# A change to a kernel

A Trainium2 kernel in Tile for eight cores. Each change is traced through the code before it is run; then its result is given, and at the end why.

## The inputs

From the reference program:

~~~python
D_MODEL = 1024
BATCH = 1
SEQ = 256
DEPTH = 2
N_MIXERS = 2
N_HEADS = 16
HEAD_DIM = D_MODEL // N_HEADS
MOBA_BLOCK = 256
MOBA_TOPK = 3
Q_CHUNK = 64
CONV_WIDTH = 31
D_FF = 2816
N_SUB = 3
N_ATTN = (DEPTH + 1) // 2
N_CONV = DEPTH // 2
EPS = 1e-6
kernel_name = "moba_conformer_conv_hybrid_adaln"
_drawn_inputs = setup_float32
def setup_float32(seed: int = 0) -> dict:
    key = jax.random.key(0)
    ks = jax.random.split(key, 24)
    D = D_MODEL
    nrm = lambda k, shape, fan_in: jax.random.normal(k, shape, jnp.float32) * (fan_in ** -0.5)
    small = lambda k, shape, s: jax.random.normal(k, shape, jnp.float32) * s
    return {
        "x": jax.random.normal(ks[0], (BATCH, SEQ, D), jnp.float32),
        "c": jax.random.normal(ks[1], (BATCH, D), jnp.float32),
        "norm_g": 1.0 + small(ks[2], (DEPTH, N_SUB, D), 0.02),
        "ada_w": nrm(ks[3], (DEPTH, D, N_SUB * 3 * D), D),
        "ada_b": small(ks[4], (DEPTH, N_SUB * 3 * D), 0.02),
        "ffn_w_in": nrm(ks[5], (DEPTH, 2, D, 2 * D_FF), D),
        "ffn_w_out": nrm(ks[6], (DEPTH, 2, D_FF, D), D_FF),
        "attn_w_qkv": nrm(ks[7], (N_ATTN, D, 3 * N_HEADS * HEAD_DIM), D),
        "attn_g_q": 1.0 + small(ks[8], (N_ATTN, HEAD_DIM), 0.02),
        "attn_g_k": 1.0 + small(ks[9], (N_ATTN, HEAD_DIM), 0.02),
        "attn_w_o": nrm(ks[10], (N_ATTN, N_HEADS * HEAD_DIM, D), N_HEADS * HEAD_DIM),
        "conv_w_pw1": nrm(ks[11], (N_CONV, D, 2 * D), D),
        "conv_b_pw1": small(ks[12], (N_CONV, 2 * D), 0.02),
        "conv_w_dw": nrm(ks[13], (N_CONV, CONV_WIDTH, D), CONV_WIDTH),
        "conv_b_dw": small(ks[14], (N_CONV, D), 0.02),
        "conv_ln_g": 1.0 + small(ks[15], (N_CONV, D), 0.02),
        "conv_ln_b": small(ks[16], (N_CONV, D), 0.02),
        "conv_w_pw2": nrm(ks[17], (N_CONV, D, D), D),
        "conv_b_pw2": small(ks[18], (N_CONV, D), 0.02),
    }
def setup_float32(seed=0):
    import zlib
    import numpy as np
    out = dict(_drawn_inputs(seed))
    spreads = {}
    factors = {'norm_g': 3.196,
     'attn_g_q': 8.0,
     'attn_g_k': 8.0,
     'conv_b_pw1': 8.0,
     'conv_b_dw': 6.927,
     'conv_ln_g': 8.0,
     'conv_ln_b': 8.0,
     'conv_b_pw2': 5.934}
    for name, (base, spread) in spreads.items():
        noise = np.random.default_rng([zlib.crc32(name.encode()), seed]).standard_normal(out[name].shape)
        drawn = base * np.exp(spread * noise) if base else spread * noise
        out[name] = __import__('jax').numpy.asarray(drawn.astype(out[name].dtype))
    for name, factor in factors.items():
        out[name] = (out[name] * factor).astype(out[name].dtype)
    return out
def setup_inputs():
    return {k: jnp.asarray(v).astype(jnp.bfloat16) for k, v in setup_float32(0).items()}
~~~

## The kernel

This version passes the check below. Lines that stand in the diff are not repeated here, as marked.

~~~python
import numpy as np
import concourse.bass as bass
from concourse import mybir
BF = mybir.dt.bfloat16
HF = mybir.dt.float16
F32 = mybir.dt.float32
I32 = mybir.dt.int32
ALU = mybir.AluOpType
ACT = mybir.ActivationFunctionType
AX = mybir.AxisListType
# ... lines 11 to 17 stand in the diff
        "ada_w": (None, ALL, None),
        "ffn_w_out": (None, None, ALL, None),
        "attn_w_o": (None, ALL, None),
        "conv_w_pw2": (None, ALL, None),
# ... lines 22 to 27 stand in the diff
    d = (k - 128 - q).astype(np.float32)
    d[d > 0] = -1e30
    slopes = np.array([2.0 ** (-8.0 * (h + 1) / 16) for h in range(16)], np.float32)
    sl = np.repeat(slopes.reshape(8, 1, 2), 128, axis=1).reshape(1024, 2)
    return d, np.ascontiguousarray(sl)
def kernel(tc, ins, outs):
    nc = tc.nc
    V, S, P, T = nc.vector, nc.scalar, nc.gpsimd, nc.tensor
    out = outs[0]
    dist_np, slope_np = alibi_tables()
    dist_d = nc.inline_tensor(dist_np, name="alibi_dist")
    slope_d = nc.inline_tensor(slope_np, name="alibi_slope")
    from contextlib import ExitStack
    with ExitStack() as st:
        W = st.enter_context(tc.sbuf_pool(name="wts", bufs=1))
        X = st.enter_context(tc.sbuf_pool(name="xch", bufs=1))
        K = st.enter_context(tc.sbuf_pool(name="wrk", bufs=2))
        PS = st.enter_context(tc.psum_pool(name="ps", bufs=1))
        def ps_up():
            return PS.tile([128, 512], F32, tag="up", bufs=4, name="ps_up")
# ... lines 48 to 57 stand in the diff
            src = ins["ada_w"][j // 3, :, (j % 3) * 3072:(j % 3) * 3072 + 3072]
            for v in range(3):
                if j == 0:
                    nc.scalar.dma_start(out=t[:, 1024 * v:1024 * v + 1024], in_=src[:, 1024 * v:1024 * v + 1024])
# ... lines 62 to 87 stand in the diff
            d = nc.sync.dma_start(out=out_, in_=in_)
            if len(chain) >= DEPTH:
                tc.add_manual_dep(d.ins, chain[-DEPTH].ins.name,
                                  mybir.DependencyInfo(mybir.DependencyClass.Sync, mybir.DependencyReason.DATA), reason="pace")
            chain.append(d)
        def load_wi(n):
            l, w = n // 2, n % 2
            t = W.tile([128, 8, 2, 352], BF, tag="wi", bufs=3, name=f"wi{n}")
            for kt in range(8):
                src = ins["ffn_w_in"][l, w, kt * 128:(kt + 1) * 128, :].rearrange("p (two f) -> p two f", two=2)
                bulk(t[:, kt], src[:, :, bass.ds(pid * 352, 352)])
# ... lines 99 to 115 stand in the diff
                src = ins["attn_w_qkv"][0, k4 * 256:(k4 + 1) * 256, :].rearrange("(kt p) f -> p kt f", p=128)
                bulk(wqkv[:, 2 * k4:2 * k4 + 2, m, :], src[:, :, bass.ds(pid * 128 + m * 1024, 128)])
        dist = W.tile([128, 256], F32, name="dist")
        bulk(dist[:], dist_d[:])
        wao = W.tile([128, 1024], BF, name="wao")
        bulk(wao[:], ins["attn_w_o"][0])
        load_ada(2)
        load_wi(1)
        load_wo(1)
        load_ada(3)
        load_wi(2)
        load_wo(2)
        load_ada(4)
        wp1 = W.tile([128, 8, 2, 128], BF, name="wp1")
        for k2 in range(2):
            for m in range(2):
                src = ins["conv_w_pw1"][0, k2 * 512:(k2 + 1) * 512, :].rearrange("(kt p) f -> p kt f", p=128)
                bulk(wp1[:, 4 * k2:4 * k2 + 4, m, :], src[:, :, bass.ds(pid * 128 + m * 1024, 128)])
        wp2 = W.tile([128, 1024], BF, name="wp2")
        bulk(wp2[:], ins["conv_w_pw2"][0])
# ... lines 136 to 153 stand in the diff
        rx_c = [X.tile([128, 8, 16], HF, name=f"rx_c{h}") for h in range(2)]
        rx_z = [X.tile([128, 8, 16], HF, name=f"rx_z{h}") for h in range(2)]
        rx_o = [X.tile([128, 1024], BF, name=f"rx_o{h}") for h in range(2)]
# ... lines 157 to 162 stand in the diff
            cc.wait_inc(s, inc, acquire=[dst[:]])
        c_t = W.tile([128, 1], F32, name="c_t")
        S.activation(c_t[:], c_raw[:], ACT.Tanh, scale=0.5)
        c_s = W.tile([128, 1], F32, name="c_s")
        V.tensor_scalar(c_s[:], c_t[:], 0.5, 0.5, ALU.mult, ALU.add)
        c_f = W.tile([128, 1], F32, name="c_f")
        V.tensor_tensor(c_f[:], c_s[:], c_raw[:], ALU.mult)
        c2 = W.tile([128, 2], HF, name="c2")
        V.tensor_copy(c2[:, 0:1], c_f[:])
        V.tensor_tensor(c2[:, 1:2], c_f[:], c2[:, 0:1], ALU.subtract)
        gp, shift, gate = [None] * 6, [None] * 6, [None] * 6
        def mods_send(j):
            pm = ps_s()
            for i in range(24):
                T.matmul(pm[:, 2 * i:2 * i + 2], ada[j][:, 128 * i:128 * i + 128], c2[:], start=True, stop=True)
            ms = K.tile([128, 24], F32, name="msend")
            V.tensor_reduce(ms[:], pm[:, 0:48].rearrange("p (c two) -> p c two", two=2), AX.X, ALU.add)
# ... lines 180 to 193 stand in the diff
            V.tensor_reduce(m[:], rx_m[j][:].rearrange("p r c -> p c r"), AX.X, ALU.add)
            V.tensor_tensor(m[:], m[:], b, ALU.add)
# ... lines 196 to 207 stand in the diff
            return t.rearrange("p (k a) -> p k a", k=8)
        xT = [W.tile([128, 128], F32, name=f"xT{h}") for h in range(2)]
        def load_xT():
# ... lines 211 to 348 stand in the diff
                    T.matmul(po[64 * hh:64 * hh + 64, 0:128], vS[kb][:, 64 * hh:64 * hh + 64], pts[:, hh * nk + kb, :],
# ... lines 350 to 499 stand in the diff
~~~

## The check

Each version is built for the chip and then run in the instruction-level simulator with its race detector on. The run must end, and the outputs must be finite and agree with the reference within bounds. A version can fail by a data race, a semaphore race, a deadlock, NaN or inf, wrong values, a read of memory that it has not written, or a refusal by the build. The simulator fills memory that was never written with NaN and refuses most reads of bytes that still belong to an earlier tile. Tile gives a tile its slot at its first write; tiles of one tag take their slots in the order in which the code first writes them, while other ready work may be reordered; a deadlock over slots is found when the kernel is built. The race detector takes semaphore waits and drains, with what follows from them, as order. Queue order serves between TensorE's matmuls and transposes, except in the row-tile case below; on another engine it does not order a compute instruction's write after an earlier compute instruction's read, whatever the distance. It also counts as data races, when nothing orders them, two engines on one PSUM bank and 32-partition quadrant, reads included; two matmuls from different row tiles of one tiling mode into one bank and quadrant; and two Pool instructions in which different Q7 cores both read or both write the same 16 partitions, the cores being counted from each operand's start partition. A wait on an engine's compute instruction covers its earlier compute instructions. Most reads of SBUF or PSUM bytes last written under another tensor's name are refused, padding included.

## Change 1, to the kernel above

~~~diff
--- before.py
+++ after.py
@@ -11,7 +11,9 @@
 G = [list(range(8))]
 ALL = ("core_a", "core_b", "hbm")
 EPS = 1e-6
+RS_MAGIC, RS_M, RS_N, RS_C = float(0x5F3759DF), -3.334442, 4.997493, 0.37550926
 DEPTH = 3
+MOD_GAP = (0, 8.0, 8.0, 8.0, 8.0, 8.0)
 def input_shard_spec():
     return {
         "c": (None, ALL),
@@ -22,6 +24,21 @@
         "conv_w_dw": (None, None, ALL),
         "conv_b_dw": (None, ALL),
     }
+def merge(chains):
+    ready = [t for t, _ in chains]
+    gens = [g for _, g in chains]
+    live = set(range(len(gens)))
+    free = 0.0
+    while live:
+        i = min(live, key=lambda k: (ready[k], k))
+        t = max(ready[i], free)
+        try:
+            pe, lat = gens[i].send(None)
+        except StopIteration:
+            live.discard(i)
+            continue
+        free = t + pe
+        ready[i] = free + lat
 def alibi_tables():
     q = np.arange(128)[:, None]
     k = np.arange(256)[None, :]
@@ -48,10 +65,13 @@
         def ps_y():
             return PS.tile([128, 512], F32, tag="y", bufs=2, name="ps_y")
         def ps_s():
-            return PS.tile([128, 512], F32, tag="s", bufs=2, name="ps_s")
-        pid = nc.sync.partition_id()
+            return PS.tile([128, 256], F32, tag="s", bufs=2, name="ps_s")
         c_raw = W.tile([128, 1], BF, name="c_raw")
         nc.scalar.dma_start(out=c_raw[:], in_=ins["c"][0, :].rearrange("(p o) -> p o", o=1))
+        st1 = W.tile([128, 128], BF, name="st1")
+        st2 = W.tile([128, 128], BF, name="st2")
+        nc.sync.dma_start(out=st1[0:72, :], in_=ins["ada_b"][0, :].rearrange("(r p) -> r p", p=128))
+        nc.sync.dma_start(out=st1[72:120, :], in_=ins["norm_g"].rearrange("l s (r p) -> (l s r) p", p=128))
         ada = []
         def load_ada(j):
             t = W.tile([128, 3072], BF, tag="ada", bufs=3, name="ada")
@@ -62,26 +82,17 @@
                 else:
                     bulk(t[:, 1024 * v:1024 * v + 1024], src[:, 1024 * v:1024 * v + 1024])
             ada.append(t)
+        load_ada(0)
+        pid = nc.sync.partition_id()
         x_raw = W.tile([32, 1024], BF, name="x_raw")
         for h in range(2):
             nc.sync.dma_start(out=x_raw[16 * h:16 * h + 16, :], in_=ins["x"][0, bass.ds(pid * 16 + 128 * h, 16), :])
-        st1 = W.tile([128, 128], BF, name="st1")
-        st2 = W.tile([128, 128], BF, name="st2")
-        nc.gpsimd.dma_start(out=st1[0:72, :], in_=ins["ada_b"][0, :].rearrange("(r p) -> r p", p=128))
-        nc.gpsimd.dma_start(out=st1[72:120, :], in_=ins["norm_g"].rearrange("l s (r p) -> (l s r) p", p=128))
         for i, nm in enumerate(("attn_g_q", "attn_g_k")):
-            for hh in range(2):
-                nc.gpsimd.dma_start(out=st1[120 + i:121 + i, 64 * hh:64 * hh + 64], in_=ins[nm][:, :])
-        nc.gpsimd.dma_start(out=st1[122:123, :], in_=ins["conv_b_dw"][:, :])
-        nc.sync.dma_start(out=st1[123:124, :], in_=ins["conv_b_pw1"][:, bass.ds(pid * 128, 128)])
-        nc.sync.dma_start(out=st1[124:125, :], in_=ins["conv_b_pw1"][:, bass.ds(pid * 128 + 1024, 128)])
-        nc.gpsimd.dma_start(out=st2[0:72, :], in_=ins["ada_b"][1, :].rearrange("(r p) -> r p", p=128))
-        nc.gpsimd.dma_start(out=st2[72:80, :], in_=ins["conv_ln_g"].rearrange("o (r p) -> (o r) p", p=128))
-        nc.gpsimd.dma_start(out=st2[80:88, :], in_=ins["conv_ln_b"].rearrange("o (r p) -> (o r) p", p=128))
-        nc.gpsimd.dma_start(out=st2[88:96, :], in_=ins["conv_b_pw2"].rearrange("o (r p) -> (o r) p", p=128))
-        nc.gpsimd.dma_start(out=st2[96:127, :], in_=ins["conv_w_dw"][0])
-        slope = W.tile([128, 2], F32, name="slope")
-        nc.sync.dma_start(out=slope[:], in_=slope_d[bass.ds(pid * 128, 128), :])
+            nc.sync.dma_start(out=st1[120 + i:121 + i, :].rearrange("o (u d) -> o u d", u=2),
+                              in_=ins[nm][:, None, :].broadcast_to([1, 2, 64]))
+        nc.sync.dma_start(out=st1[122:123, :], in_=ins["conv_b_dw"][:, :])
+        nc.sync.dma_start(out=st1[123:125, :],
+                          in_=ins["conv_b_pw1"].rearrange("o (m f) -> (o m) f", m=2)[:, bass.ds(pid * 128, 128)])
         wi, wo = [], []
         chain = []
         def bulk(out_, in_):
@@ -99,17 +110,33 @@
             wi.append(t)
         def load_wo(n):
             l, w = n // 2, n % 2
-            t = W.tile([128, 3, 1024], BF, tag="wo", bufs=3, name=f"wo{n}")
-            P.memset(t[0:32, 2, :], 0.0)
+            t = W.tile([128, 3, 1024], BF, tag="wo", bufs=4, name=f"wo{n}")
+            V.memset(t[0:32, 2, :], 0.0)
             src = ins["ffn_w_out"][l, w]
             bulk(t[:, 0, :], src[0:128, :])
             bulk(t[:, 1, :], src[128:256, :])
             bulk(t[32:128, 2, :], src[256:352, :])
             wo.append(t)
-        load_ada(0)
+        ident = W.tile([128, 128], HF, name="ident")
+        V.memset(ident[:], 0.0)
+        P.affine_select(out=ident[:], in_=ident[:], compare_op=ALU.not_equal, fill=1.0, base=0,
+                        pattern=[[-1, 128]], channel_multiplier=1)
+        ones = W.tile([128, 128], HF, name="ones")
+        V.memset(ones[:], 1.0)
+        epsr = W.tile([1, 256], F32, name="epsr")
+        V.memset(epsr[:], EPS)
+        oner = W.tile([1, 128], F32, name="oner")
+        V.memset(oner[:], 1.0)
         load_wi(0)
+        load_ada(1)
         load_wo(0)
-        load_ada(1)
+        nc.sync.dma_start(out=st2[0:72, :], in_=ins["ada_b"][1, :].rearrange("(r p) -> r p", p=128))
+        nc.sync.dma_start(out=st2[72:80, :], in_=ins["conv_ln_g"].rearrange("o (r p) -> (o r) p", p=128))
+        nc.sync.dma_start(out=st2[80:88, :], in_=ins["conv_ln_b"].rearrange("o (r p) -> (o r) p", p=128))
+        nc.sync.dma_start(out=st2[88:96, :], in_=ins["conv_b_pw2"].rearrange("o (r p) -> (o r) p", p=128))
+        nc.sync.dma_start(out=st2[96:127, :], in_=ins["conv_w_dw"][0])
+        slope = W.tile([128, 2], F32, name="slope")
+        nc.sync.dma_start(out=slope[:], in_=slope_d[bass.ds(pid * 128, 128), :])
         wqkv = W.tile([128, 8, 3, 128], BF, name="wqkv")
         for k4 in range(4):
             for m in range(3):
@@ -136,18 +163,6 @@
         load_ada(5)
         load_wi(3)
         load_wo(3)
-        ident = W.tile([128, 128], HF, name="ident")
-        P.memset(ident[:], 0.0)
-        P.affine_select(out=ident[:], in_=ident[:], compare_op=ALU.not_equal, fill=1.0, base=0,
-                        pattern=[[-1, 128]], channel_multiplier=1)
-        ones = W.tile([128, 128], HF, name="ones")
-        V.memset(ones[:], 1.0)
-        hsel = W.tile([128, 2], HF, name="hsel")
-        V.memset(hsel[:], 0.0)
-        V.memset(hsel[0:64, 0:1], 1.0)
-        V.memset(hsel[64:128, 1:2], 1.0)
-        identf = W.tile([128, 128], F32, name="identf")
-        V.tensor_copy(identf[:], ident[:])
         rx_m = [X.tile([128, 8, 24], F32, name=f"rx_m{j}") for j in range(6)]
         rx_h = [[X.tile([128, 8, 128], HF, name=f"rx_h{j}{h}") for h in range(2)] for j in range(6)]
         rx_y = [[X.tile([128, 8, 128], HF, name=f"rx_y{j}{h}") for h in range(2)] for j in range(6)]
@@ -157,6 +172,8 @@
         shared = rx_m + sum(rx_h, []) + sum(rx_y, []) + rx_c + rx_z + rx_o
         cc = st.enter_context(tc.collective(replica_groups=G, shared_outs=[t[:] for t in shared], sems=len(shared)))
         sem_of = {id(t): s for t, s in zip(shared, cc.sems)}
+        EN = mybir.EngineType
+        st.enter_context(tc.manual_schedule(engines={EN.PE, EN.Activation, EN.DVE, EN.Pool}))
         def send(dst, src, **kw):
             s = sem_of[id(dst)]
             inc = cc.remote_dma_broadcast_einops(dst[:], src, remote_sem=s, **kw)
@@ -180,14 +197,36 @@
             send(rx_m[j], ms[:], repeat="R p f -> S p R f")
         pst1 = W.tile([128, 128], F32, name="pst1")
         pst2 = W.tile([128, 128], F32, name="pst2")
+        hblk = W.tile([128, 128], HF, name="hblk")
+        identf = W.tile([128, 128], F32, name="identf")
+        bg2 = W.tile([128, 1], F32, name="bg2")
+        gqk = W.tile([128, 2], F32, name="gqk")
+        bias = W.tile([128, 2, 256], F32, name="bias")
+        diag = W.tile([128, 31, 128], HF, name="diag")
+        ub = W.tile([128, 288], HF, name="ub")
+        gb = W.tile([128, 8], F32, name="gb")
+        gh4 = W.tile([128, 8], F32, name="gh4")
         def params1():
             p = ps_s()
             T.matmul(p[:, 0:125], st1[0:125, :], ident[0:125, 0:125], start=True, stop=True)
             S.copy(pst1[:, 0:125], p[:, 0:125])
+            V.tensor_scalar(pst1[:, 72:120], pst1[:, 72:120], RS_C, None, ALU.mult)
         def params2():
             p = ps_s()
             T.matmul(p[:, 0:127], st2[0:127, :], ident[0:127, 0:127], start=True, stop=True)
             S.copy(pst2[:, 0:127], p[:, 0:127])
+            V.tensor_scalar(pst2[:, 72:80], pst2[:, 72:80], RS_C, None, ALU.mult)
+            V.tensor_scalar(pst2[:, 96:127], pst2[:, 96:127], 0.5, None, ALU.mult)
+        def attn_prep():
+            for hh in range(2):
+                V.tensor_scalar(bias[:, hh, :], dist[:], slope[:, hh:hh + 1], -1.0, ALU.mult, ALU.mult)
+            V.tensor_scalar(gqk[:, 0:1], pst1[:, 120:121], -0.125 * RS_C, None, ALU.mult)
+            V.tensor_scalar(gqk[:, 1:2], pst1[:, 121:122], RS_C, None, ALU.mult)
+        dn = [0]
+        def mk_diag(n):
+            for t in range(dn[0], min(31, dn[0] + n)):
+                P.tensor_scalar(diag[:, t, :], ident[:], pst2[:, 96 + t:97 + t], None, ALU.mult)
+            dn[0] += n
         def mods_fin(j):
             b = (pst1 if j < 3 else pst2)[:, 24 * (j % 3):24 * (j % 3) + 24]
             m = W.tile([128, 24], F32, name=f"mod{j}")
@@ -196,12 +235,14 @@
             g = W.tile([128, 8], F32, name=f"gp{j}")
             V.scalar_tensor_tensor(g[:], m[:, 8:16], 1.0, pst1[:, 72 + 8 * j:80 + 8 * j], ALU.add, ALU.mult)
             gp[j], shift[j] = g, m[:, 0:8]
-            if j % 3 == 1:
+            if j == 1:
                 gate[j] = m[:, 16:24]
             else:
                 gt = W.tile([128, 8], F32, name=f"gt{j}")
                 V.tensor_scalar(gt[:], m[:, 16:24], 0.5, None, ALU.mult)
                 gate[j] = gt[:]
+            if j == 4:
+                V.tensor_tensor(gb[:], m[:, 16:24], pst2[:, 88:96], ALU.mult)
         def bc(a):
             return a[:, :, None].broadcast_to([128, 8, 16])
         def v3(t):
@@ -211,138 +252,144 @@
             p = ps_s()
             for kt in range(8):
                 T.matmul(p[:, 32 * kt:32 * kt + 32], x_raw[:, 128 * kt:128 * kt + 128], ident[0:32, 0:32], start=True, stop=True)
-            pv = p[:, 0:256].rearrange("p (k a) -> p k a", k=8)
+            pv = p[:].rearrange("p (k a) -> p k a", k=8)
             for h in range(2):
                 V.tensor_copy(v3(xT[h][:]), pv[:, :, 16 * h:16 * h + 16])
-        epst = W.tile([128, 1], F32, name="epst")
-        V.memset(epst[:], EPS)
-        def rstd_of(src, n, name):
-            v = K.tile([128, n], F32, name=name + "_v")
-            y = K.tile([128, n], F32, name=name + "_y")
-            S.activation(v[:], src, ACT.Ln, bias=epst[:])
-            S.activation(y[:], v[:], ACT.Exp, scale=-0.5)
+        def rsqrt(v, shape, name):
+            y = K.tile(shape, F32, name=name + "_y")
+            a = K.tile(shape, F32, name=name + "_a")
+            V.tensor_scalar(y[:].bitcast(I32), v.bitcast(I32), -0.5, RS_MAGIC, ALU.mult, ALU.add)
+            V.tensor_tensor(a[:], y[:], y[:], ALU.mult)
+            V.tensor_tensor(a[:], a[:], v, ALU.mult)
+            V.scalar_tensor_tensor(a[:], a[:], RS_M, a[:], ALU.add, ALU.mult)
+            V.scalar_tensor_tensor(y[:], a[:], RS_N, y[:], ALU.add, ALU.mult)
             return y
-        def norm_send(j, h):
-            x = xT[h]
+        stat = {}
+        def norm_a(j, h, x):
             sq = K.tile([128, 128], HF, name="sq")
-            S.activation(sq[:], x[:], ACT.Square, scale=1.0 / 32)
+            S.activation(sq[:], x, ACT.Square, scale=1.0 / 32)
             p = ps_s()
+            T.matmul(p[:, 0:16], oner[:], epsr[:, 0:16], start=True, stop=False)
             for kt in range(8):
-                T.matmul(p[:, 0:16], ones[:], sq[:, 16 * kt:16 * kt + 16], start=(kt == 0), stop=(kt == 7))
+                T.matmul(p[:, 0:16], ones[:], sq[:, 16 * kt:16 * kt + 16], start=False, stop=(kt == 7))
+            stat[h] = p
+        def norm_b(j, h, x):
             xg = K.tile([128, 128], F32, name="xg")
-            P.tensor_tensor(v3(xg[:]), v3(x[:]), bc(gp[j]), ALU.mult)
-            r = rstd_of(p[:, 0:16], 16, "rstd")
+            V.tensor_tensor(v3(xg[:]), v3(x), bc(gp[j]), ALU.mult)
+            return xg
+        def norm_c(j, h, xg, r):
             V.tensor_tensor(v3(xg[:]), v3(xg[:]), r[:, None, :].broadcast_to([128, 8, 16]), ALU.mult)
             hs = K.tile([128, 128], HF, name="hs", bufs=3)
             V.tensor_tensor(v3(hs[:]), v3(xg[:]), bc(shift[j]), ALU.add)
             send(rx_h[j][h], hs[:], repeat="R p f -> S p R f")
+        def resid(j, h):
+            p = ps_s()
+            T.matmul(p[:, 0:128], identf[:], xT[h][:], start=True, stop=False)
+            for r in range(8):
+                T.matmul(p[:, 0:128], ident[:], rx_y[j][h][:, r, :], start=False, stop=(r == 7))
+            x = p[:, 0:128]
+            xg = norm_b(j + 1, h, x)
+            norm_a(j + 1, h, x)
+            S.copy(xT[h][:], x)
+            yield 1.0, 0.2
+            r = rsqrt(stat[h][:, 0:16], [128, 16], "rs")
+            norm_c(j + 1, h, xg, r)
+            yield 0.0, 3.6
         def hk(j, h, kt):
             return rx_h[j][h][:].rearrange("p r (k a) -> p k r a", k=8)[:, kt]
-        def proj_send(j, h, lhs, rhs, nk):
+        def proj_send(j, h, g, lhs, rhs, nk):
             ys = K.tile([128, 8, 128], HF, name="ys", tag="ys", bufs=3)
-            for half in range(2):
-                py = ps_y()
-                for o in range(4):
-                    oo = half * 4 + o
+            yv = ys[:].rearrange("p s (k a) -> p k s a", k=8)
+            for q in range(4):
+                if q % 2 == 0:
+                    py = ps_y()
+                c0 = 256 * (q % 2)
+                for o in range(2):
                     for i in range(nk):
-                        T.matmul(py[:, 128 * o:128 * o + 128], lhs(i, oo), rhs(i), start=(i == 0), stop=(i == nk - 1))
-                dst = ys[:].rearrange("p s (k a) -> p k s a", k=8)[:, 4 * half:4 * half + 4]
-                src = py[:].rearrange("p (k s a) -> p k s a", k=4, s=8)
-                if half == 0:
-                    for o in range(4):
-                        S.activation(dst[:, o], src[:, o], ACT.Identity, scale=gate[j][:, o:o + 1])
-                else:
-                    V.tensor_tensor(ys[:].rearrange("p s (k a) -> p k s a", k=8)[:, 4:8], src,
-                                    gate[j][:, 4:8, None, None].broadcast_to([128, 4, 8, 16]), ALU.mult)
-            send(rx_y[j][h], ys[:], rearrange="R p S f -> S p R f")
-        def resid(j, h):
-            p = ps_s()
-            for r in range(8):
-                T.matmul(p[:, 0:128], ident[:], rx_y[j][h][:, r, :], start=(r == 0), stop=(r == 7))
-            V.tensor_tensor(xT[h][:], xT[h][:], p[:, 0:128], ALU.add)
+                        T.matmul(py[:, c0 + 128 * o:c0 + 128 * o + 128], lhs(i, 2 * q + o), rhs(i), start=(i == 0), stop=(i == nk - 1))
+                src = py[:, c0:c0 + 256].rearrange("p (k s a) -> p k s a", k=2, s=8)
+                na = (0, 2, 0, 1)[q]
+                for o in range(na):
+                    S.activation(yv[:, 2 * q + o], src[:, o], ACT.Identity, scale=g[:, 2 * q + o:2 * q + o + 1])
+                if na < 2:
+                    V.tensor_tensor(yv[:, 2 * q + na:2 * q + 2], src[:, na:2],
+                                    g[:, 2 * q + na:2 * q + 2, None, None].broadcast_to([128, 2 - na, 8, 16]), ALU.mult)
+                if q == 3:
+                    send(rx_y[j][h], ys[:], rearrange="R p S f -> S p R f")
+                yield 0.135 * nk, (2.3 if q == 3 else 0.0)
         OFF = (0, 128, 224)
-        gts = {}
-        def ffn_up(j, n, h):
+        def ffn(j, n, h):
             pa, pb = ps_up(), ps_up()
+            g = K.tile([128, 3, 128], HF, name="g")
             for two, pp in ((0, pa), (1, pb)):
                 for i in range(3):
                     for kt in range(8):
                         T.matmul(pp[:, 128 * i:128 * i + 128], wi[n][:, kt, two, OFF[i]:OFF[i] + 128], hk(j, h, kt),
                                  start=(kt == 0), stop=(kt == 7))
-            th = K.tile([128, 384], F32, name="th")
-            S.activation(th[:], pa[:, 0:384], ACT.Tanh, scale=0.5)
-            sg = K.tile([128, 384], F32, name="sg")
-            V.scalar_tensor_tensor(sg[:], th[:], 1.0, pa[:, 0:384], ALU.add, ALU.mult)
-            g = K.tile([128, 3, 128], HF, name="g")
+                    if i < 2:
+                        yield 0.54, 0.0
+                if two == 0:
+                    th = K.tile([128, 384], F32, name="th")
+                    S.activation(th[:], pa[:, 0:384], ACT.Tanh, scale=0.5)
+                    sg = K.tile([128, 384], F32, name="sg")
+                    V.scalar_tensor_tensor(sg[:], th[:], 1.0, pa[:, 0:384], ALU.add, ALU.mult)
+                    yield 0.54, 0.0
             V.scalar_tensor_tensor(g[:].rearrange("p i t -> p (i t)"), sg[:], 0.5, pb[:, 0:384], ALU.mult, ALU.mult)
-            gts[(j, h)] = g
-        def ffn_down(j, n, h):
-            g = gts[(j, h)]
-            proj_send(j, h, lambda i, o: wo[n][:, i, 128 * o:128 * o + 128], lambda i: g[:, i, :], 3)
-        bias = W.tile([128, 2, 256], F32, name="bias")
-        gq8 = W.tile([128, 1], F32, name="gq8")
-        def attn_prep():
-            for hh in range(2):
-                V.tensor_scalar(bias[:, hh, :], dist[:], slope[:, hh:hh + 1], None, ALU.mult)
-            V.tensor_scalar(gq8[:], pst1[:, 120:121], 0.125, None, ALU.mult)
+            yield 0.54, 0.8
+            yield from proj_send(j, h, gate[j], lambda i, o: wo[n][:, i, 128 * o:128 * o + 128], lambda i: g[:, i, :], 3)
         kT = [W.tile([128, 128], HF, name=f"kT{h}") for h in range(2)]
         vS = [W.tile([128, 128], HF, name=f"vS{h}") for h in range(2)]
         def attn(j, h):
             p = ps_up()
-            for m in range(3):
+            sq = K.tile([128, 256], HF, name="qsq")
+            for m in (1, 0):
                 for kt in range(8):
                     T.matmul(p[:, 128 * m:128 * m + 128], wqkv[:, kt, m, :], hk(j, h, kt), start=(kt == 0), stop=(kt == 7))
-            sq = K.tile([128, 256], HF, name="qsq", bufs=1)
-            S.activation(sq[:], p[:, 0:256], ACT.Square, scale=0.125)
+                S.activation(sq[:, 128 * m:128 * m + 128], p[:, 128 * m:128 * m + 128], ACT.Square, scale=0.125)
+                yield 0.54, 0.0
+            pvt = ps_s()
+            for kt in range(8):
+                T.matmul(pvt[:, 0:128], wqkv[:, kt, 2, :], hk(j, h, kt), start=(kt == 0), stop=(kt == 7))
+            vT = K.tile([128, 128], HF, name="vT")
+            S.copy(vT[:], pvt[:, 0:128])
             pm = ps_s()
-            for m in range(2):
-                T.matmul(pm[:, 2 * m:2 * m + 2], sq[:, 128 * m:128 * m + 128], hsel[:], start=True, stop=True)
-            r4 = rstd_of(pm[:, 0:4], 4, "r4")
-            L = K.tile([128, 4, 64], F32, name="L", bufs=1)
-            V.tensor_copy(L[:], r4[:, :, None].broadcast_to([128, 4, 64]))
-            pr = ps_s()
-            for m in range(2):
-                T.matmul(pr[:, 128 * m:128 * m + 128], L[:, 2 * m:2 * m + 2, :].rearrange("p a b -> p (a b)"), identf[:],
-                         start=True, stop=True)
-            rb = K.tile([128, 256], F32, name="rb", bufs=1)
-            S.copy(rb[:], pr[:, 0:256])
-            qT = K.tile([128, 128], HF, name="qT")
-            V.scalar_tensor_tensor(qT[:], p[:, 0:128], gq8[:], rb[:, 0:128], ALU.mult, ALU.mult)
-            V.scalar_tensor_tensor(kT[h][:], p[:, 128:256], pst1[:, 121:122], rb[:, 128:256], ALU.mult, ALU.mult)
-            vT = K.tile([128, 128], HF, name="vT")
-            S.copy(vT[:], p[:, 256:384])
+            T.matmul(pm[:], oner[:], epsr[:], start=True, stop=False)
+            T.matmul(pm[:], hblk[:], sq[:], start=False, stop=True)
             pv = ps_s()
             T.matmul(pv[:, 0:128], vT[:], ident[:], start=True, stop=True)
             S.copy(vS[h][:], pv[:, 0:128])
+            r = rsqrt(pm[:], [128, 256], "r4")
+            qT = K.tile([128, 128], HF, name="qT")
+            V.scalar_tensor_tensor(kT[h][:], p[:, 128:256], gqk[:, 1:2], r[:, 128:256], ALU.mult, ALU.mult)
+            V.scalar_tensor_tensor(qT[:], p[:, 0:128], gqk[:, 0:1], r[:, 0:128], ALU.mult, ALU.mult)
+            yield 1.3, 3.0
             nk = h + 1
+            sc = K.tile([128, 2, 128 * nk], F32, name=f"sc{h}", bufs=1)
+            mn = K.tile([128, 2], F32, name="mn")
+            pe = K.tile([128, 2, 128 * nk], HF, name=f"pe{h}", bufs=1)
+            sm = K.tile([128, 2], F32, name="sm")
+            rs = K.tile([128, 2], F32, name="rs2")
+            dg = K.tile([128, 2, 128], HF, name="dg")
             pcs = [ps_up(), ps_up()]
             for hh in range(2):
                 for kb in range(nk):
                     T.matmul(pcs[hh][:, 128 * kb:128 * kb + 128], qT[64 * hh:64 * hh + 64, :], kT[kb][64 * hh:64 * hh + 64, :],
                              start=True, stop=True)
-            sc = K.tile([128, 2, 128 * nk], F32, name=f"sc{h}", bufs=1)
-            mx = K.tile([128, 2], F32, name="mx")
-            nmx = K.tile([128, 2], F32, name="nmx")
+                V.tensor_tensor_reduce(sc[:, hh, :], pcs[hh][:, 0:128 * nk], bias[:, hh, 256 - 128 * nk:256], 1.0, 3e38,
+                                       ALU.add, ALU.min, mn[:, hh:hh + 1])
+                S.activation(pe[:, hh, :], sc[:, hh, :], ACT.Exp, scale=-1.0, bias=mn[:, hh:hh + 1], accum_out=sm[:, hh:hh + 1])
             for hh in range(2):
-                V.tensor_tensor_reduce(sc[:, hh, :], pcs[hh][:, 0:128 * nk], bias[:, hh, 256 - 128 * nk:256], 1.0, -3e38,
-                                       ALU.add, ALU.max, mx[:, hh:hh + 1])
-            V.tensor_scalar(nmx[:], mx[:], -1.0, None, ALU.mult)
-            pe = K.tile([128, 2, 128 * nk], HF, name=f"pe{h}", bufs=1)
-            sm = K.tile([128, 2], F32, name="sm")
-            for hh in range(2):
-                S.activation(pe[:, hh, :], sc[:, hh, :], ACT.Exp, bias=nmx[:, hh:hh + 1], accum_out=sm[:, hh:hh + 1])
-            rs = K.tile([128, 2], F32, name="rs")
-            V.reciprocal(rs[:], sm[:])
-            pn = K.tile([128, 2, 128 * nk], HF, name=f"pn{h}", bufs=1)
-            for hh in range(2):
-                V.tensor_scalar(pn[:, hh, :], pe[:, hh, :], rs[:, hh:hh + 1], None, ALU.mult)
+                V.reciprocal(rs[:, hh:hh + 1], sm[:, hh:hh + 1])
+                V.tensor_scalar(dg[:, hh, :], ident[:], rs[:, hh:hh + 1], None, ALU.mult)
+            yield 0.14 * nk, 2.0
             pt = ps_up()
+            pts = K.tile([128, 2 * nk, 128], HF, name=f"pts{h}", bufs=1)
             for hh in range(2):
                 for kb in range(nk):
                     i = hh * nk + kb
-                    T.matmul(pt[:, 128 * i:128 * i + 128], pn[:, hh, 128 * kb:128 * kb + 128], ident[:], start=True, stop=True)
-            pts = K.tile([128, 2 * nk, 128], HF, name=f"pts{h}", bufs=1)
+                    T.matmul(pt[:, 128 * i:128 * i + 128], pe[:, hh, 128 * kb:128 * kb + 128], dg[:, hh, :], start=True, stop=True)
             S.copy(pts[:].rearrange("p i t -> p (i t)"), pt[:, 0:256 * nk])
+            yield 0.14 * nk, 0.8
             po = ps_s()
             for hh in range(2):
                 for kb in range(nk):
@@ -350,150 +397,114 @@
                              start=(kb == 0), stop=(kb == nk - 1))
             o = K.tile([128, 128], HF, name="o")
             V.tensor_copy(o[:], po[:, 0:128])
-            proj_send(j, h, lambda i, oo: wao[:, 128 * oo:128 * oo + 128], lambda i: o[:], 1)
-        diag = W.tile([128, 31, 128], HF, name="diag")
-        ub = W.tile([128, 288], HF, name="ub")
-        bg2 = W.tile([128, 1], F32, name="bg2")
-        gb = W.tile([128, 8], F32, name="gb")
-        def conv_prep():
-            params2()
-            V.memset(ub[:, 0:30], 0.0)
-            V.tensor_scalar(bg2[:], pst1[:, 124:125], 0.5, None, ALU.mult)
-        dn = [0]
-        def mk_diag(n):
-            for t in range(dn[0], min(31, dn[0] + n)):
-                V.tensor_scalar(diag[:, t, :], ident[:], pst2[:, 96 + t:97 + t], 0.5, ALU.mult, ALU.mult)
-            dn[0] += n
-        def conv_a(j, h):
+            yield 0.14 * nk, 0.5
+            yield from proj_send(j, h, gate[j], lambda i, oo: wao[:, 128 * oo:128 * oo + 128], lambda i: o[:], 1)
+        def conv(j, h):
             p = ps_up()
+            th = K.tile([128, 128], F32, name="cth")
             for m in (1, 0):
                 for kt in range(8):
                     T.matmul(p[:, 128 * m:128 * m + 128], wp1[:, kt, m, :], hk(j, h, kt), start=(kt == 0), stop=(kt == 7))
-            th = K.tile([128, 128], F32, name="cth")
-            S.activation(th[:], p[:, 128:256], ACT.Tanh, scale=0.5, bias=bg2[:])
+                if m == 1:
+                    S.activation(th[:], p[:, 128:256], ACT.Tanh, scale=0.5, bias=bg2[:])
+                    yield 0.54, 0.0
             aa = K.tile([128, 128], F32, name="caa")
-            S.activation(aa[:], p[:, 0:128], ACT.Identity, bias=pst1[:, 123:124])
+            V.tensor_scalar(aa[:], p[:, 0:128], pst1[:, 123:124], None, ALU.add)
             V.scalar_tensor_tensor(ub[:, 30 + 128 * h:158 + 128 * h], th[:], 1.0, aa[:], ALU.add, ALU.mult)
+            yield 0.54, 0.9
             pc = ps_up()
             for t in range(31):
                 T.matmul(pc[:, 0:128], diag[:, t, :], ub[:, 128 * h + t:128 * h + t + 128], start=(t == 0), stop=(t == 30))
             cs = K.tile([128, 128], HF, name="cs")
             S.activation(cs[:], pc[:, 0:128], ACT.Identity, bias=pst1[:, 122:123])
             send(rx_c[h], cs[:].rearrange("p (s a) -> p s a", s=8), rearrange="R p S f -> S p R f")
-        def conv_b(j, h):
+            yield 2.1, 1.8
             u = rx_c[h]
             sq = K.tile([128, 8, 16], HF, name="usq")
             S.activation(sq[:], u[:], ACT.Square, scale=1.0 / 32)
-            p = ps_s()
+            ps = ps_s()
             for r in range(8):
-                T.matmul(p[:, 0:16], ones[:], u[:, r, :], start=(r == 0), stop=(r == 7))
-            for r in range(8):
-                T.matmul(p[:, 16:32], ones[:], sq[:, r, :], start=(r == 0), stop=(r == 7))
+                T.matmul(ps[:, 0:16], ones[:], u[:, r, :], start=(r == 0), stop=(r == 7))
             mean = K.tile([128, 16], F32, name="mean")
-            V.tensor_scalar(mean[:], p[:, 0:16], 1.0 / 1024, None, ALU.mult)
+            V.tensor_scalar(mean[:], ps[:, 0:16], 1.0 / 1024, None, ALU.mult)
+            z = K.tile([128, 8, 16], F32, name="z")
+            V.tensor_tensor(z[:], u[:], mean[:, None, :].broadcast_to([128, 8, 16]), ALU.subtract)
             m2 = K.tile([128, 16], F32, name="m2")
             V.tensor_tensor(m2[:], mean[:], mean[:], ALU.mult)
+            pq = ps_s()
+            for r in range(8):
+                T.matmul(pq[:, 0:16], ones[:], sq[:, r, :], start=(r == 0), stop=(r == 7))
             var = K.tile([128, 16], F32, name="var")
-            V.tensor_tensor(var[:], p[:, 16:32], m2[:], ALU.subtract)
-            r = rstd_of(var[:], 16, "lrstd")
-            z = K.tile([128, 8, 16], F32, name="z")
-            V.tensor_tensor(z[:], u[:], mean[:, None, :].broadcast_to([128, 8, 16]), ALU.subtract)
+            V.scalar_tensor_tensor(var[:], pq[:, 0:16], EPS, m2[:], ALU.add, ALU.subtract)
+            V.tensor_tensor(z[:], z[:], bc(pst2[:, 72:80]), ALU.mult)
+            r = rsqrt(var[:], [128, 16], "rs")
             V.tensor_tensor(z[:], z[:], r[:, None, :].broadcast_to([128, 8, 16]), ALU.mult)
-            V.tensor_tensor(z[:], z[:], bc(pst2[:, 72:80]), ALU.mult)
             V.tensor_tensor(z[:], z[:], bc(pst2[:, 80:88]), ALU.add)
-            th = K.tile([128, 8, 16], F32, name="zth")
-            S.activation(th[:], z[:], ACT.Tanh, scale=0.5)
-            V.scalar_tensor_tensor(z[:], th[:], 1.0, z[:], ALU.add, ALU.mult)
+            tz = K.tile([128, 8, 16], F32, name="zth")
+            S.activation(tz[:], z[:], ACT.Tanh, scale=0.5)
             zs = K.tile([128, 8, 16], HF, name="zs")
-            V.tensor_scalar(zs[:], z[:], 0.5, None, ALU.mult)
+            V.scalar_tensor_tensor(zs[:], tz[:], 1.0, z[:], ALU.add, ALU.mult)
             send(rx_z[h], zs[:], rearrange="R p S f -> S p R f")
             V.tensor_tensor(v3(xT[h][:]), v3(xT[h][:]), bc(gb), ALU.add)
-        def conv_c(j, h):
+            yield 0.6, 5.5
             zr = rx_z[h][:].rearrange("p r a -> p (r a)")
-            proj_send(j, h, lambda i, oo: wp2[:, 128 * oo:128 * oo + 128], lambda i: zr, 1)
+            yield from proj_send(j, h, gate[j], lambda i, oo: wp2[:, 128 * oo:128 * oo + 128], lambda i: zr, 1)
         def emit_out(h):
+            p = ps_s()
+            T.matmul(p[:, 0:128], identf[:], xT[h][:], start=True, stop=False)
+            for r in range(8):
+                T.matmul(p[:, 0:128], ident[:], rx_y[5][h][:, r, :], start=False, stop=(r == 7))
             xb = K.tile([128, 128], BF, name="xb")
-            V.tensor_copy(xb[:], xT[h][:])
+            V.tensor_copy(xb[:], p[:, 0:128])
+            yield 0.8, 0.4
             ob = K.tile([16, 1024], BF, name="ob", tag="ys", bufs=3)
-            for half in range(2):
-                p = ps_y()
-                for k in range(4):
-                    kt = half * 4 + k
-                    T.matmul(p[0:16, 128 * k:128 * k + 128], xb[:, 16 * kt:16 * kt + 16], ident[:], start=True, stop=True)
-                if half == 0:
-                    S.copy(ob[:, 0:512], p[0:16, :])
-                else:
-                    V.tensor_copy(ob[:, 512:1024], p[0:16, :])
+            for q in range(4):
+                if q % 2 == 0:
+                    po = ps_y()
+                c0 = 256 * (q % 2)
+                for k in range(2):
+                    kt = q * 2 + k
+                    T.matmul(po[0:16, c0 + 128 * k:c0 + 128 * k + 128], xb[:, 16 * kt:16 * kt + 16], ident[:], start=True, stop=True)
+                (V.tensor_copy if q % 2 else S.copy)(ob[:, 256 * q:256 * q + 256], po[0:16, c0:c0 + 256])
             send(rx_o[h], ob[:], repeat="R p f -> S (R p) f")
             nc.sync.dma_start(out=out[0, 128 * h:128 * h + 128, :], in_=rx_o[h][:])
+            yield 0.6, 0.0
+        def half(h):
+            for j in range(6):
+                if j == 1:
+                    yield from attn(j, h)
+                elif j == 4:
+                    yield from conv(j, h)
+                else:
+                    yield from ffn(j, (0, 0, 1, 2, 2, 3)[j], h)
+                if j < 5:
+                    yield from resid(j, h)
+            yield from emit_out(h)
+        def mods():
+            for j in range(1, 6):
+                mods_send(j)
+                mk_diag(8)
+                yield 0.6, 4.0
+                if j == 1:
+                    params2()
+                    attn_prep()
+                    V.tensor_scalar(bg2[:], pst1[:, 124:125], 0.5, None, ALU.mult)
+                mods_fin(j)
+                yield 0.0, MOD_GAP[j]
         mods_send(0)
         load_xT()
+        V.tensor_copy(identf[:], ident[:])
+        V.memset(hblk[:], 0.0)
+        V.memset(hblk[0:64, 0:64], 1.0)
+        V.memset(hblk[64:128, 64:128], 1.0)
+        V.memset(ub[:, 0:30], 0.0)
         params1()
-        conv_prep()
+        rs0 = []
+        for h in range(2):
+            norm_a(0, h, xT[h][:])
+            rs0.append(rsqrt(stat[h][:, 0:16], [128, 16], "rs"))
         mods_fin(0)
-        norm_send(0, 0)
-        norm_send(0, 1)
-        ffn_up(0, 0, 0)
-        mk_diag(8)
-        ffn_down(0, 0, 0)
-        mods_send(1)
-        ffn_up(0, 0, 1)
-        mods_fin(1)
-        attn_prep()
-        resid(0, 0)
-        norm_send(1, 0)
-        ffn_down(0, 0, 1)
-        mods_send(2)
-        attn(1, 0)
-        mods_fin(2)
-        resid(0, 1)
-        norm_send(1, 1)
-        mk_diag(8)
-        resid(1, 0)
-        norm_send(2, 0)
-        attn(1, 1)
-        mods_send(3)
-        ffn_up(2, 1, 0)
-        ffn_down(2, 1, 0)
-        mods_fin(3)
-        resid(1, 1)
-        norm_send(2, 1)
-        mk_diag(8)
-        ffn_up(2, 1, 1)
-        resid(2, 0)
-        norm_send(3, 0)
-        ffn_down(2, 1, 1)
-        mods_send(4)
-        ffn_up(3, 2, 0)
-        mods_fin(4)
-        V.tensor_tensor(gb[:], gate[4], pst2[:, 88:96], ALU.mult)
-        mk_diag(8)
-        resid(2, 1)
-        norm_send(3, 1)
-        ffn_down(3, 2, 0)
-        mods_send(5)
-        ffn_up(3, 2, 1)
-        mods_fin(5)
-        resid(3, 0)
-        norm_send(4, 0)
-        ffn_down(3, 2, 1)
-        conv_a(4, 0)
-        resid(3, 1)
-        norm_send(4, 1)
-        conv_b(4, 0)
-        conv_a(4, 1)
-        conv_c(4, 0)
-        conv_b(4, 1)
-        resid(4, 0)
-        norm_send(5, 0)
-        conv_c(4, 1)
-        ffn_up(5, 3, 0)
-        resid(4, 1)
-        norm_send(5, 1)
-        ffn_down(5, 3, 0)
-        ffn_up(5, 3, 1)
-        resid(5, 0)
-        emit_out(0)
-        ffn_down(5, 3, 1)
-        resid(5, 1)
-        emit_out(1)
+        for h in range(2):
+            xg = norm_b(0, h, xT[h][:])
+            norm_c(0, h, xg, rs0[h])
+        merge([(0.0, half(0)), (0.8, half(1)), (4.0, mods())])
~~~

### Trace

1. Hunks in the diff's order.
 - Constants: RS_MAGIC, RS_M, RS_N, RS_C and MOD_GAP are added.
 - `merge(chains)` is a new host-side interleaver of generators.
 - `ps_s` shrinks to [128,256], same tag "s", bufs 2. The `st1` loads move to SP and `load_ada(0)` moves forward.
 - `load_wo`: tag "wo" goes to bufs 4 and its memset moves to DVE. `ident`, `ones`, `epsr`, `oner` move or are new; the `st2` and `slope` loads move to SP after `load_wo(0)`.
 - `hsel` is removed. `tc.manual_schedule` covers PE, Activation, DVE and Pool.
 - `hblk`, `identf`, `bg2`, `gqk`, `bias`, `diag`, `ub`, `gb` are declared before use, `gh4` is declared; `params1`/`params2` gain scalings; `mk_diag` moves to Pool.
 - Rsqrt becomes an integer guess with one polynomial step on DVE. `resid` folds xT in through `identf`; `ffn`, `attn`, `conv`, `emit_out` become generators.
 - The tail replaces a fixed call list by `merge([(0.0, half(0)), (0.8, half(1)), (4.0, mods())])`; `conv_prep` is gone.

2. `load_ada(0)` is now called above `def bulk`. Is an unbound name reached? For j = 0 the branch is `nc.scalar.dma_start`, so `bulk` is not looked up, and `load_ada(1)` comes after the definition. Closed by `if j == 0:`.

3. PSUM shape: does anything overrun 256 columns of an "s" tile? `load_xT` ends at 32*7+32 = 256, `params1` at 125, `params2` at 127, `attn` pm at 256, `resid` at 128, `mods_send` at 48. All fit, and a 1 KiB tile lies inside one 2 KiB bank.

4. Rsqrt numbers. y0 = bits(MAGIC - i/2), t = v*y0*y0 near 1, then y = y0*(t*(t-3.334442)+4.997493), which is 2.663*y0 at t = 1; times RS_C 0.37550926 that gives 1.000. RS_C is applied in `pst1[:, 72:120]`, `pst2[:, 72:80]` and both columns of `gqk`. Integer operands go through fp32 on DVE, as the Trainium skill's VectorE page states, so the guess loses only low bits. Each DVE op has one PSUM input (`v`). The factor is consistent.

5. Softmax sign: q carries -0.125, `bias` carries -1, so sc is the negated score; the min is minus the maximum score; `Exp(scale=-1.0, bias=mn)` is exp(score - max). Masked entries become about +1e30*slope and their exponentials are 0. The reciprocal is folded into `dg`, used as the diagonal in the transposing matmul. Signs agree.

6. The eps seed `T.matmul(p[:, 0:16], oner[:], epsr[:, 0:16], start=True, stop=False)` starts its group on the PE, which is the seeding that the PSUM page asks for instead of an engine write. Rows start at partition 0 and the later matmuls use the full array, so no two row tiles of one tiling mode meet. Nothing fails here.

7. Order of tracing under `merge`. half(0) starts at 0.0: its first chunk is 0.54, free = 0.54, ready = 0.54. Next smallest is again half(0), 0.54 to 1.08. Then half(1) (0.8) runs 1.08 to 1.62, half(0) (1.08) 1.62 to 2.16, half(1) (1.62) 2.16 to 2.70, half(0) 2.70 to 3.24, half(1) 3.24 to 3.78, half(0) (3.24) 3.78 to 4.32, half(1) (3.78) 4.32 to 4.86. Now half(0) is ready at 4.32, half(1) at 4.86 and mods at 4.0, so mods is chosen. At this point half(0) has run five ffn chunks and half(1) four; neither has reached `resid(0, h)`, so `gp[1]` being None is not touched yet.

8. First trip of `mods()`, j = 1, up to its yield:
 `mods_send(j)`
 `mk_diag(8)`
 `yield 0.6, 4.0`
 `mods_send(1)` reads ada[1] and c2, writes a fresh "s" tile, reduces it into ms and sends it. `mk_diag(8)` has dn[0] = 0, so t runs 0..7 and Pool issues `P.tensor_scalar(diag[:, t, :], ident[:], pst2[:, 96 + t:97 + t], None, ALU.mult)`, with pst2 columns 96 to 103 as pointer scalars. Operands are SBUF, and all start at partition 0, so Pool legality and the core mapping hold.

9. Who writes pst2 before that read? The declaration `pst2 = W.tile([128, 128], F32, name="pst2")` writes nothing. Its writers are the `S.copy(pst2[:, 0:127], p[:, 0:127])` and two in-place scalings inside `params2()`. Does the startup call it? The startup list is `mods_send(0)`, `load_xT()`, identf, hblk, ub, `params1()`, the two norms, `mods_fin(0)`, `norm_b`/`norm_c`. `mods_fin(0)` takes pst1. `params2()` is absent; it used to run inside `conv_prep()`, called right after `params1()`, and that block is removed.

10. The sole remaining call is in `mods()` after the first yield: `if j == 1: params2()`. So it is traced one chunk later than the first `mk_diag(8)`, at a model time past 4.0 + 0.6 + 4.0. Could some other chain trace it first? `half(h)` contains no call of `params2`, and `conv`, the other reader of pst2, does not write it. Could reordering rescue the read? Dependencies follow tracing order, so the later S.copy would be ordered after the Pool read rather than before it; Pool and Activation are also both in `manual_schedule`. Eight reads hence precede every write of pst2, whatever the schedule.

11. Effect. Tile gives pst2 its slot at its first write, which has not occurred when these eight reads are traced. Either the read is refused as touching bytes not written under that name, or it returns NaN fill; diag columns 0 to 7 would then feed the conv matmuls and NaN would spread. The read itself comes first. The trips j = 2, 3, 4 read columns 104 to 126 after `params2`, and only the first trip is bad.

12. Remaining places. Tag "s" has 2 slots and `stat[h]` stays live over the yield in `resid`; both halves there with a `mods_send` between could block PE while DVE is in order, which needs a long run of `merge` to settle and is only possible. "up" holds at most pa and pb per half, 4; "y" at most one per half, 2. "wo" with 4 slots lets all four DVE memsets issue without a release. The engines that `send` uses stand in left-out lines.

13. Weighing: the certain fault is the unwritten pst2 read by the first `mk_diag(8)`, met on every schedule and as early as tracing; slot blocking over "s" is only possible. The forecast is a read of memory never written, with NaN or a build-time refusal as the alternative forms of the same fault.

Verdict before the run: it reads memory that it has not written, or goes out of bounds (chance of passing: 4 in 100).

### Result

The version read memory that it had not written, or went out of bounds.

~~~text
concourse.bass_interp.WorkerFailure: Worker process crashed during simulation: 1 (exit code 1), 2 (exit code 1), 3 (exit code 1), 4 (exit code 1), 5 (exit code 1), 6 (exit code 1), 7 (exit code 1), 8 (exit code 1)
Worker 1 raised RuntimeError: Attempt to read data for sbuf tensor pst2_294 (id: 75) accessed memory that's uninitialized
(The other workers' errors are in this exception's `raised`, and on stderr.)
~~~

## Trying a fix

Steps 9 and 10 found this fault: `pst2_294` in the message is the tile `pst2`, whose columns 96 to 103 the first `mk_diag(8)` reads before `params2()` is traced. A repair must trace that call after `params2()`; moving it below the `if j == 1:` block leaves `params2()` where the change put it.

~~~diff
--- before.py
+++ after.py
@@ -484,5 +484,4 @@
             for j in range(1, 6):
                 mods_send(j)
-                mk_diag(8)
                 yield 0.6, 4.0
                 if j == 1:
@@ -490,4 +489,5 @@
                     attn_prep()
                     V.tensor_scalar(bg2[:], pst1[:, 124:125], 0.5, None, ALU.mult)
+                mk_diag(8)
                 mods_fin(j)
                 yield 0.0, MOD_GAP[j]
~~~

Every `mk_diag(8)` now follows the copy and the scaling of `pst2`. The 31 diagonals are complete in the trip j = 4, before `mods_fin(4)` sets `gp[4]`, which both halves need before `conv`. No tile is added and the order in `merge` stays. The remaining risk is a fault that the crash hid, chiefly a race in the new order. Chance of passing: 72 in 100.

The patched version passed the check.

The run confirms that tracing each `mk_diag(8)` after `params2()` cures the fault; the patched version was not run on a chip. No wait beyond the needed dependency is added. Given up is the place of the Pool operations before the first yield: eight in each of the trips j = 1 to 3 and seven in the trip j = 4. Calling `params2()` ahead of `mk_diag(8)` on the j = 1 trip, or after `params1()` at startup, is another place to mend; neither was run.

## Why change 1 failed

The deciding rule, that memory must be written before it is read, is in the check's text; Tile draws its dependencies in the order of tracing, so the write must be traced first. Before the change `conv_prep()` kept it, by calling `params2()` ahead of every `mk_diag(8)`. A chip would be harmed too (not run): the code itself builds eight of the `diag` blocks from leftover bytes, and `conv` multiplies by them.

The trace in hindsight. The forecast was right; steps 8 to 10 decided it. Step 10 is false in calling `conv` "the other reader of pst2": `mods_fin` reads it too, from j = 3 on, which is also after `params2()`. Step 1 is false in having the `slope` load move to SP: it was on `nc.sync` before and only moves later in the code. The same holds for its "The `st1` loads move to SP" as to the two `conv_b_pw1` loads, which were on `nc.sync` already and are now one. Step 4's "Each DVE op has one PSUM input (`v`)" should say at most one: three of the five operations in `rsqrt` do not read `v`, and in `conv` `v` is the SBUF tile `var`. Step 12 is false in "The engines that `send` uses stand in left-out lines": the whole body of `send` is printed, in the diff and the kernel, and it names no engine. Step 13 is false in having the fault met "as early as tracing": the build accepted the version, and the read was refused during the simulation. None of these slips touches the forecast. The result settles step 11's alternative: the simulator refused the read. Step 12's doubt over the "s" slots: the patched version has the same code there and passed.

To carry over. When straight-line calls become generators, check for each removed setup call, such as `conv_prep()`, that its writes are still traced before every reader, across each yield.
